# A change to a kernel

A Trainium2 kernel in raw Bass. Each change is traced through the code before it is run; then its result is given, and at the end why.

## The inputs

From the reference program:

~~~python
D_MODEL = 1024
BATCH = 1
SEQ = 1024
DEPTH = 1
DEC_BATCH = 1
DEC_SEQ = 64
PAST_LEN = 2048
CHUNK = 64
QBLOCK = 128
N_HEADS = 8
HEAD_DIM = 64
ATTN_W = N_HEADS * HEAD_DIM
CONV_CH = 512
CONV_W = 31
D_FF = 2816
FFN_CONV_W = 3
N_IN = 3 * ATTN_W + 2 * CONV_CH + 2 * D_MODEL
SPLITS = (ATTN_W, 2 * ATTN_W, 3 * ATTN_W, 3 * ATTN_W + CONV_CH,
          3 * ATTN_W + 2 * CONV_CH, 3 * ATTN_W + 2 * CONV_CH + D_MODEL)
EPS = 1e-6
kernel_name = "hybrid_stickbreak_conformer_convffn_stream_step"
_drawn_inputs = setup_inputs
def setup_inputs(seed: int = 0) -> dict:
    key = jax.random.key(seed)
    ks = jax.random.split(key, 32)
    f32 = jnp.float32
    nrm = lambda k, shape, s: jax.random.normal(k, shape, f32) * s
    gain = lambda k, shape: 1.0 + 0.02 * jax.random.normal(k, shape, f32)
    return {
        "x_prompt": nrm(ks[0], (BATCH, SEQ, D_MODEL), 1.0),
        "x_sample": nrm(ks[1], (DEC_BATCH, DEC_SEQ, D_MODEL), 1.0),
        "cache_sb_k": nrm(ks[2], (DEPTH, DEC_BATCH, PAST_LEN, N_HEADS, HEAD_DIM), 1.0),
        "cache_sb_v": nrm(ks[3], (DEPTH, DEC_BATCH, PAST_LEN, N_HEADS, HEAD_DIM), 1.0),
        "state_conv": nrm(ks[4], (DEPTH, DEC_BATCH, CONV_W - 1, CONV_CH), 0.5),
        "state_ffn_conv": nrm(ks[5], (DEPTH, DEC_BATCH, FFN_CONV_W - 1, 2 * D_FF), 1.0),
        "norm1_g": gain(ks[6], (DEPTH, D_MODEL)),
        "w_in": nrm(ks[7], (DEPTH, D_MODEL, N_IN), D_MODEL ** -0.5),
        "b_in": nrm(ks[8], (DEPTH, N_IN), 0.02),
        "q_norm_g": gain(ks[9], (DEPTH, HEAD_DIM)),
        "k_norm_g": gain(ks[10], (DEPTH, HEAD_DIM)),
        "w_attn_out": nrm(ks[11], (DEPTH, ATTN_W, D_MODEL), ATTN_W ** -0.5),
        "dw_w": nrm(ks[12], (DEPTH, CONV_W, CONV_CH), CONV_W ** -0.5),
        "dw_b": nrm(ks[13], (DEPTH, CONV_CH), 0.02),
        "cn_g": gain(ks[14], (DEPTH, CONV_CH)),
        "cn_b": nrm(ks[15], (DEPTH, CONV_CH), 0.02),
        "w_conv_out": nrm(ks[16], (DEPTH, CONV_CH, D_MODEL), CONV_CH ** -0.5),
        "b_conv_out": nrm(ks[17], (DEPTH, D_MODEL), 0.02),
        "w_out": nrm(ks[18], (DEPTH, D_MODEL, D_MODEL), D_MODEL ** -0.5),
        "norm2_g": gain(ks[19], (DEPTH, D_MODEL)),
        "w_up": nrm(ks[20], (DEPTH, D_MODEL, 2 * D_FF), D_MODEL ** -0.5),
        "ffn_dw_w": nrm(ks[21], (DEPTH, FFN_CONV_W, 2 * D_FF), FFN_CONV_W ** -0.5),
        "ffn_dw_b": nrm(ks[22], (DEPTH, 2 * D_FF), 0.02),
        "w_down": nrm(ks[23], (DEPTH, D_FF, D_MODEL), D_FF ** -0.5),
        "final_g": gain(ks[24], (D_MODEL,)),
    }
def setup_inputs(seed=0):
    import zlib
    import numpy as np
    out = dict(_drawn_inputs(seed))
    spreads = {}
    factors = {'q_norm_g': 53.983,
     'dw_b': 4.344,
     'cn_g': 7.491,
     'cn_b': 8.0,
     'b_conv_out': 5.238,
     'norm2_g': 2.804,
     'ffn_dw_b': 4.219,
     'final_g': 8.13}
    for name, (base, spread) in spreads.items():
        noise = np.random.default_rng([zlib.crc32(name.encode()), seed]).standard_normal(out[name].shape)
        drawn = base * np.exp(spread * noise) if base else spread * noise
        out[name] = __import__('jax').numpy.asarray(drawn.astype(out[name].dtype))
    for name, factor in factors.items():
        out[name] = (out[name] * factor).astype(out[name].dtype)
    return out
~~~

## The kernel

This version passes the check below. Parts that the changes do not touch are left out, as marked.

~~~python
from contextlib import ExitStack
import concourse.bass as bass
from concourse import mybir
from concourse.bass import ds
F32 = mybir.dt.float32
F32R = mybir.dt.float32r
BF16 = mybir.dt.bfloat16
ALU = mybir.AluOpType
ACT = mybir.ActivationFunctionType
AX_X = mybir.AxisListType.X
P = 128
D = 1024
SEQ, DEC, PAST = 1024, 64, 2048
T = SEQ + DEC
H, DH = 8, 64
AW = H * DH
CC, CW = 512, 31
# ... lines 18 to 24 left out
QB = 64
NB = T // QB
UCOLS = CW - 1 + T + CW - 1
U_SAMPLE = CW - 1 + SEQ
COUT = SEQ + CW - 1 + DEC
NSLOT = 5
def attention_units():
    units = []
    for i in range(SEQ // P):
# ... lines 34 to 36 left out
        for n, (a, b) in enumerate(spans):
            for hd in range(2):
                units.append((i, hd, a, b - a, n == 0, n == len(spans) - 1, None, 0 if n == 0 else None))
# ... lines 40 to 43 left out
UNITS = attention_units()
NU = len(UNITS)
ROUNDS = [tuple(range(u, min(u + 2, NU))) for u in range(0, NU, 2)]
NR = len(ROUNDS) + 2
PASTS = [u for u, x in enumerate(UNITS) if x[6] is not None]
# ... lines 49 to 56 left out
def build(nc, a, o, scr):
    ctx = ExitStack()
    with ctx:
        def sb(name, shape, dt=F32, c=ctx):
            return c.enter_context(nc.sbuf_tensor(name, shape, dt))
# ... lines 62 to 67 left out
        prm = sb("prm", [P, 88])
        dww = sb("dww", [P, 4, CW])
        ffw = sb("ffw", [P, FW, 44])
        epst = sb("epst", [P, 1])
        conv_state = sb("conv_state", [P, 4, CW - 1])
        ffn_state = sb("ffn_state", [P, 2, 44])
        PRM_BIN, PRM_DWB, PRM_CNG, PRM_CNB, PRM_BCO, PRM_FDB = 0, 24, 28, 32, 36, 44
        utail = sb("utail", [P, 4, 2 * (CW - 1)])
# ... lines 76 to 79 left out
        hhi = sb("hhi", [P, KT, T + DEC], F32R, hctx)
# ... lines 81 to 84 left out
        def gate_bias(g):
            at = PRM_BIN + 8 + KT * (g % 2) + g // 2
            return prm[:, at:at + 1]
        def later(n, least=1):
            return not isinstance(n, int) or n >= least
        def split_passes(x_hi, x_lo, y_hi, y_lo):
            return ((x_hi, y_hi), (x_hi, y_lo), (x_lo, y_hi))
# ... lines 92 to 98 stand in the diff
        hi_done, lo_done = sem("hi_done"), sem("lo_done")
        g_in2, b_in2 = sem("g_in2"), sem("b_in2")
        pj_ready, qkv_ev, stat_done = sem("pj_ready"), sem("qkv_ev"), sem("stat_done")
        main_added, stage_init = sem("main_added"), sem("stage_init")
        b_ev, a_ev, kv_out, v_copy, wt_ready = sem("b_ev"), sem("a_ev"), sem("kv_out"), sem("v_copy"), sem("wt_ready")
        gate_ev, gate_out2, c_out, o_out = sem("gate_ev"), sem("gate_out2"), sem("c_out"), sem("o_out")
# ... lines 105 to 112 left out
        def load_slot(sp, s, p, col):
# ... lines 114 to 116 left out
            sp.dma_start(wraw[:, s % 2, :].rearrange("p (k n) -> p k n", k=KT),
                         w_in[:, :, ds(col, P)]).then_inc(raw_in[s % 2], 16)
# ... lines 119 to 122 left out
        def load_bias(sp, p):
            sp.dma_start(bqkv[:, :].rearrange("p (x c) -> p x c", x=3),
                         a["b_in"][0, 0:3 * AW].rearrange("(x n) -> x n", x=3)[:, ds(P * p, P)]
# ... lines 126 to 130 left out
        def slot_hi(act, s, p):
# ... lines 132 to 136 left out
            act.activation(whi[:, s, :], wraw[:, s % 2, :], ACT.Copy).then_inc(hi_done, 1)
        def qkv_stats(act, p, t):
# ... lines 139 to 141 left out
            for g in range(4):
                ins = act.activation(junk[:, g, :], stage[:, t, DH * g:DH * g + DH], ACT.Square,
                                     accum_out=ssq[:, 4 * t + g:4 * t + g + 1])
            ins.then_inc(stat_done, 1)
        def qkv_evac(dve, p, t):
# ... lines 147 to 153 left out
            if t < NT - 1:
                dve.tensor_tensor(stage[:, t, :], PJ[t % 2][:, 0:3 * P], bqkv[:, :], ALU.add).then_inc(qkv_ev, 1)
                return
            y = stage[64:P, t, :]
            dve.wait_ge(stage_init, 1)
            dve.tensor_tensor(y, PJ[t % 2][0:64, 0:3 * P], bqkv[64:P, :], ALU.add).then_inc(main_added, 1)
            dve.wait_ge(main_added, p + 1)
            dve.tensor_tensor(y, PJ[t % 2][64:P, 0:3 * P], y, ALU.add).then_inc(qkv_ev, 1)
        def qkv_half(pe, p, t, half):
            if half == 0:
# ... lines 164 to 167 left out
                elif later(p):
                    pe.wait_ge(a_ev, 3 * p)
                    pe.wait_ge(b_ev, 3 * p)
            tok = slice(TOK[t], TOK[t] + P)
            for k in range(4 * half, 4 * half + 4):
                ws = slice(P * k, P * k + P)
                if t == NT - 1:
                    for n, w in enumerate((whi, wlo)):
# ... lines 176 to 178 left out
                for n, (x, w) in enumerate(split_passes(hhi, hlo, whi, wlo)):
# ... lines 180 to 183 left out
        with ExitStack() as c1:
# ... lines 185 to 192 left out
            dww_rows = sb("dww_rows", [CW, CC], c=c1)
            ffw_rows = sb("ffw_rows", [44, FW, P], c=c1)
            fst_rows = sb("fst_rows", [44, 2, P], c=c1)
            cst_rows = sb("cst_rows", [CW - 1, CC], c=c1)
# ... lines 197 to 207 left out
            def _(sp):
# ... lines 209 to 217 left out
                sp.dma_start(g1[:, :], a["norm1_g"][0:1, :].to_broadcast([P, D])).then_inc(g_in, 16)
# ... lines 219 to 226 left out
                rows = lambda ap, n: ap.rearrange("(r c) -> r c", r=n)
                sp.dma_start(prm_rows[0:24, :], rows(a["b_in"][0, 3 * AW:], 24)).then_inc(par_in, 16)
                sp.dma_start(prm_rows[24:28, :], rows(a["dw_b"][0], 4)).then_inc(par_in, 16)
                sp.dma_start(prm_rows[28:32, :], rows(a["cn_g"][0], 4)).then_inc(par_in, 16)
                sp.dma_start(prm_rows[32:36, :], rows(a["cn_b"][0], 4)).then_inc(par_in, 16)
                sp.dma_start(prm_rows[36:44, :], rows(a["b_conv_out"][0], 8)).then_inc(par_in, 16)
                sp.dma_start(prm_rows[44:88, :], rows(a["ffn_dw_b"][0], 44)).then_inc(par_in, 16)
                sp.dma_start(dww_rows[:, :], a["dw_w"][0]).then_inc(par_in, 16)
                sp.dma_start(ffw_rows[:, :, :], a["ffn_dw_w"][0].rearrange("w (r c) -> r w c", c=P)).then_inc(par_in, 16)
                sp.dma_start(fst_rows[:, :, :], a["state_ffn_conv"][0, 0].rearrange("w (r c) -> r w c", c=P)).then_inc(par_in, 16)
                sp.dma_start(cst_rows[:, :], a["state_conv"][0, 0]).then_inc(par_in, 16)
                for t in range(4, NT):
# ... lines 239 to 248 stand in the diff
            def _(pool):
                pool.memset(ident[:, :], 0.0).then_inc(maskf_done, 1)
                pool.memset(maskf[:, :, :], 0.0).then_inc(maskf_done, 1)
                pool.memset(epst[:, :], EPS).then_inc(maskf_done, 1)
                pool.memset(stage[0:64, NT - 1, :], 0.0).then_inc(stage_init, 1)
# ... lines 254 to 259 left out
                for half in range(2):
                    rows = slice(64 * half, 64 * half + 64)
                    pool.wait_ge(maskf_done, 5 + half)
                    pool.affine_select(out=maskf[rows, 1, :], in_=maskf[rows, 1, :], compare_op=ALU.is_gt,
# ... lines 264 to 267 left out
            def hi_parts(act, t):
                for j in range(2):
                    act.wait_ge(xt_ready, t + 1)
                    new = 64 if t == NT - 1 else 0
                    act.activation(hhi[:, 4 * j:4 * j + 4, TOK[t] + new:TOK[t] + P],
                                   XB[2 * (t % 2) + j][:, :].rearrange("p (k t) -> p k t", k=4)[:, :, new:],
                                   ACT.Copy).then_inc(h_hi_done, 1)
            def third_hi(act):
                act.wait_ge(raw2_in, 16)
                act.activation(whi[:, 2, :], wraw2[:, :], ACT.Copy).then_inc(hi_done, 1)
# ... lines 278 to 281 left out
            def _(act):
                act.wait_ge(maskf_done, 3)
                act.activation(sd[:, NT:NT + 1], epst[:, 0:1], ACT.Sqrt)
                for t in range(NT):
# ... lines 286 to 292 left out
                    act.activation(sd[:, t:t + 1], ss[:, t:t + 1], ACT.Sqrt, bias=epst[:, 0:1],
                                   scale=1.0 / D).then_inc(sd_done, 1)
# ... lines 295 to 309 left out
            def _(dve):
                def lo_parts(t):
                    for j in range(2):
                        dve.wait_ge(h_hi_done, 2 * t + j + 1)
                        new = 64 if t == NT - 1 else 0
                        if new:
                            dve.tensor_tensor(hhi[:, 4 * j:4 * j + 4, T:T + DEC],
# ... lines 317 to 323 left out
                def parameters():
# ... lines 325 to 329 left out
                    dve.tensor_copy(prm[:, :], b4[:, 0:88]).then_inc(par_done, 1)
                    dve.tensor_copy(ffw[:, :, :], b4[:, 88:220].rearrange("p (w r) -> p w r", w=3)).then_inc(par_done, 1)
                    dve.tensor_copy(ffn_state[:, :, :], b4[:, 220:308].rearrange("p (w r) -> p w r", w=2)).then_inc(par_done, 1)
                    dve.tensor_copy(dww[:, :, :], b5[:, 0:128].rearrange("p (k w) -> p k w", k=4)[:, :, 0:CW]).then_inc(par_done, 1)
                    dve.tensor_copy(conv_state[:, :, :],
                                    b5[:, 128:256].rearrange("p (k w) -> p k w", k=4)[:, :, 0:CW - 1]).then_inc(par_done, 1)
                dve.wait_ge(g_in, 16)
                for t in range(NT):
# ... lines 338 to 340 left out
                    dve.scalar_tensor_tensor(out=xt[:, t % 3, :], in0=xt[:, t % 3, :], scalar=rs[:, t:t + 1],
                                             in1=g1[:, :], op0=ALU.mult, op1=ALU.mult).then_inc(xn_done, 1)
# ... lines 343 to 359 left out
            def _(pe):
                def parameters():
# ... lines 362 to 368 left out
                    for k in range(4):
                        pe.transpose(b5[:, 32 * k:32 * k + CW], dww_rows[:, P * k:P * k + P], ident[0:CW, 0:CW])
                        mm = pe.transpose(b5[:, 128 + 32 * k:128 + 32 * k + CW - 1], cst_rows[:, P * k:P * k + P],
                                          ident[0:CW - 1, 0:CW - 1])
# ... lines 373 to 393 left out
        with ExitStack() as c2:
            vnew = sb("vnew", [P, NT, P], c=c2)
            kT = sb("kT", [P, T], c=c2)
            qT = sb("qT", [P, SEQ], c=c2)
            qs = sb("qs", [P, P], c=c2)
# ... lines 399 to 407 left out
            c_sb = sb("c_sb", [P, COUT], c=c2)
# ... lines 409 to 415 left out
            sdq_done, rsq_done, m1_done, norm_done = sem("sdq_done"), sem("rsq_done"), sem("m1_done"), sem("norm_done")
            bias_b_done = sem("bias_b_done")
            u_state, act_ev = sem("u_state"), sem("act_ev")
            z_ready, sig_done, scan_done, w_done = sem("z_ready"), sem("sig_done"), sem("scan_done"), sem("w_done")
            av_done, o_ev, tap_done = sem("av_done"), sem("o_ev"), sem("tap_done")
            ZB, WB, OB = bank[2:4], bank[4:6], bank[6:8]
# ... lines 422 to 426 left out
            def dealt(carried, own):
                out = [[] for _ in range(NR)]
                for p in range(PAIRS):
                    taps = [(p - 1, CW - sum(carried[p]) + k) for k in range(sum(carried[p]))]
                    taps += [(p, k) for k in range(sum(own[p]))]
                    assert sum(own[p]) + (sum(carried[p + 1]) if p < PAIRS - 1 else 0) == CW
# ... lines 433 to 435 left out
                        taps = taps[n:]
                return out
            TAPS = dealt([[0, 0, 0, 0, 0, 0, 0, 0, 0, 0, 0, 0, 0, 0, 0, 0, 0],
                          [0, 0, 0, 0, 0, 0, 0, 0, 0, 0, 0, 0, 0, 0, 0, 0, 0],
# ... lines 440 to 448 stand in the diff
            def _(sp):
                def load_past(p, j, kv):
                    x = j % 3 if kv == "k" else j % 2
                    if kv == "k" and j == 3:
# ... lines 453 to 468 left out
                    sp.dma_start(dst[:, x, :, :], src[:, 4 * (3 - j):4 * (3 - j) + 4, ds(P * p, P)]
                                 ).then_inc(s_in[x], 16)
                def store_kv(p):
                    sp.wait_ge(norm_done, 3 * p + 3)
                    for x, name in ((1, "k"), (2, "v")):
                        dst = o[f"{name}_prompt"][0, 0].rearrange("(t r) h d -> r t (h d)", r=P)
                        sp.dma_start(dst[:, :, ds(P * p, P)], stage[:, 0:NT - 1, P * x:P * x + P]).then_inc(kv_out, 16)
                        dst = o[f"{name}_sample"][0, 0].rearrange("t h d -> t (h d)")
                        sp.dma_start(dst[:, ds(P * p, P)], stage[64:P, NT - 1, P * x:P * x + P]).then_inc(kv_out, 16)
                def store_c(p):
                    sp.wait_ge(tap_done, CW * p + CW)
                    dst = scr["c"][ds(p, 1)].rearrange("a p t -> (a p) t")
                    sp.dma_start(dst[:, 0:SEQ], c_sb[:, 0:SEQ]).then_inc(c_out, 16)
                    sp.dma_start(dst[:, SEQ:T], c_sb[:, U_SAMPLE:COUT]).then_inc(c_out, 16)
                def store_o(p):
                    sp.wait_ge(o_ev, 3 * p + 3)
                    sp.dma_start(scr["o"][ds(p, 1)].rearrange("a p t -> (a p) t"), o_sb[:, :]).then_inc(o_out, 16)
# ... lines 486 to 532 left out
            def _(pool):
                pool.memset(qs[:, :], 0.0).then_inc(init_done, 1)
                pool.memset(sn[:, :, 512:513], 1.0).then_inc(init_done, 1)
                pool.memset(u[:, :, 0:CW - 1], 0.0).then_inc(init_done, 1)
            @block.scalar
            def _(act):
                def b_evac(p, c):
# ... lines 540 to 542 left out
                    if later(need):
                        act.wait_ge(a_ev, need)
                    act.wait_ge(bias_b_done, p + 1)
                    act.activation(sigb[:, 0:c1_ - c0], PJ[(9 + 2 * c) % 2][:, 0:c1_ - c0], ACT.Sigmoid,
                                   bias=bias_b[:, :]).then_inc(b_ev, 1)
                def state(p):
                    if later(p, 2):
                        act.wait_ge(tap_done, CW * (p - 1))
                    act.activation(u[:, ds(p % 2, 1), U_SAMPLE:U_SAMPLE + CW - 1].rearrange("p a t -> p (a t)"),
                                   conv_state[:, ds(p, 1), :].rearrange("p a t -> p (a t)"), ACT.Copy).then_inc(u_state, 1)
                def tails(p):
                    act.wait_ge(a_ev, 3 * p + 3)
                    act.wait_ge(u_state, 3 * p + 1)
                    for x, first in enumerate((SEQ, UCOLS - (CW - 1))):
                        act.activation(utail[:, ds(p, 1), (CW - 1) * x:(CW - 1) * (x + 1)].rearrange("p a t -> p (a t)"),
                                       u[:, ds(p % 2, 1), first:first + CW - 1].rearrange("p a t -> p (a t)"),
                                       ACT.Copy).then_inc(u_state, 1)
# ... lines 560 to 565 stand in the diff
                        act.wait_ge(av_done, NU * (p - 1) + PASTS[0])
                    act.activation(vnew[:, :, :], stage[:, :, 2 * P:3 * P], ACT.Copy).then_inc(v_copy, 1)
                def qk_evac(p, n):
                    act.wait_ge(wt_ready, NWT * p + n + 1)
                    if later(p):
                        act.wait_ge(z_ready, NU * p)
                    j, b = n % 3, WB[n % 2]
# ... lines 573 to 582 stand in the diff
                    act.wait_ge(z_ready, NU * p + s + 1)
                    if s >= 2:
                        act.wait_ge(scan_done, NU * p + s - 1)
                    elif later(p):
                        act.wait_ge(scan_done, NU * p)
# ... lines 588 to 590 left out
                    act.activation(sn[:, s % 2, 512 - n:512], z, ACT.Sigmoid, scale=-DH ** -0.5)
                    act.activation(sg[:, s % 4, 0:n], z, ACT.Sigmoid, scale=DH ** -0.5).then_inc(sig_done, 1)
                def w_evac(p, s):
# ... lines 594 to 598 left out
                    act.activation(wT[:, s % 2, 0:n], WB[WT_JOBS.index(f"w{s}") % 2][:, 0:n], ACT.Copy).then_inc(act_ev, 1)
                def past_evac(p, j):
# ... lines 601 to 604 left out
                    act.activation(kTpast[:, j % 2, :], WB[n % 2][:, :], ACT.Copy).then_inc(act_ev, 1)
                def o_evac(p, g):
# ... lines 607 to 610 left out
                    if g < 2:
                        act.activation(o_sb[:, 512 * g:512 * g + 512], OB[g][:, :], ACT.Copy).then_inc(o_ev, 1)
                        return
                    for hd in range(2):
                        r = slice(DH * hd, DH * hd + DH)
                        ins = act.activation(o_sb[r, SEQ:T], OB[0][r, QB * hd:QB * hd + QB], ACT.Copy)
                    ins.then_inc(o_ev, 1)
                def gate_evac(n):
# ... lines 619 to 627 left out
                    act.activation(gst2[:, g % 3, c0:c1_], PJ[n % 2][:, 0:c1_ - c0], ACT.Sigmoid,
                                   bias=gate_bias(g)).then_inc(gate_ev, 1)
# ... lines 630 to 635 left out
                        past_evac(p, j)
                    if r in (7, 15):
                        o_evac(p, r // 8)
                    if r == 1:
                        tails(p)
# ... lines 641 to 646 stand in the diff
                            qkv_stats(act, p + 1, r - 1)
                        if r == 10:
                            roots(p + 1)
                        if r in B_EVAC_ROUND:
                            b_evac(p + 1, B_EVAC_ROUND[r])
# ... lines 652 to 657 left out
                    b_evac(p + 1, 2)
                    for n in (4, 5):
                        qk_evac(p + 1, n)
                    o_evac(p, 2)
                    copy_v(p + 1)
# ... lines 663 to 668 stand in the diff
                            gate_evac(r - 1)
                        if r == 15:
                            gate_evac(13)
                        if r in (5, 8, 11, 14):
                            slot_hi(act, r // 3 - 1, 5)
# ... lines 674 to 692 left out
            def _(dve):
                def next_bias(p):
                    if later(p):
                        dve.wait_ge(b_ev, 3 * p)
                    bias = prm[:, ds(PRM_BIN + 4 + p, 1)]
                    dve.tensor_tensor(bias_b[:, :], bias, bias, ALU.max).then_inc(bias_b_done, 1)
                def a_evac(p, c):
# ... lines 700 to 702 left out
                    if c == 0 and later(p, 2):
                        dve.wait_ge(u_state, 3 * (p - 1))
                        dve.wait_ge(tap_done, CW * (p - 1))
                    bias = prm[:, ds(PRM_BIN + p, 1)]
                    parts = [(c0, c1_)] if c1_ <= SEQ else [(c0, SEQ), (SEQ, c1_)]
                    for x0, x1 in parts:
                        at = x0 + (CW - 1 if x0 < SEQ else 2 * (CW - 1))
                        ins = dve.scalar_tensor_tensor(
                            out=u[:, ds(p % 2, 1), at:at + x1 - x0].rearrange("p a t -> p (a t)"),
                            in0=PJ[(10 + 2 * c) % 2][:, x0 - c0:x1 - c0], scalar=bias, in1=sigb[:, x0 - c0:x1 - c0],
                            op0=ALU.add, op1=ALU.mult)
# ... lines 714 to 731 stand in the diff
                        if later(p):
                            dve.wait_ge(m1_done, 3 * p)
                        dve.reciprocal(rsq[:, :], sdq[:, :]).then_inc(rsq_done, 1)
                        dve.wait_ge(rsq_done, p + 1)
                        dve.wait_ge(qkv_ev, NT * p + NT)
                        if isinstance(p, int) and p == 0:
                            dve.wait_ge(g_in2, 64)
                    t0 = 3 * third
                    x = stage[:, t0:t0 + 3, 0:2 * P].rearrange("p t (g d) -> p t g d", d=DH)
# ... lines 741 to 748 stand in the diff
                    dve.wait_ge(sig_done, NU * p + s + 1)
                    x = sn[:, s % 2, 512 - n:513][:, ::-1]
                    if s >= 2 or later(p):
                        dve.wait_ge(w_done, NU * p + max(s - 1, 0))
                    init = 1.0 if first else run[:, back % 3, 512 - UNITS[back][3]:513 - UNITS[back][3]]
                    dve.tensor_tensor_scan(run[:, s % 3, 512 - n:513][:, ::-1], x, x, init, ALU.mult,
                                           ALU.min).then_inc(scan_done, 1)
                    dve.wait_ge(scan_done, NU * p + s + 1)
                    dve.tensor_tensor(sg[:, s % 4, 0:n], sg[:, s % 4, 0:n], run[:, s % 3, 513 - n:513],
                                      ALU.mult).then_inc(w_done, 1)
# ... lines 759 to 801 left out
            def _(pe):
# ... lines 803 to 807 left out
                def ab_half(p, n, half):
                    if half == 0:
# ... lines 810 to 815 left out
                        else:
                            pe.wait_ge(a_ev, 3 * p + n // 2)
                    c0, c1_ = CHUNKS[n // 2]
                    slot = 3 + n % 2
                    for k in range(4 * half, 4 * half + 4):
                        ws = slice(P * k, P * k + P)
                        for i, (w, x) in enumerate(split_passes(whi, wlo, hhi, hlo)):
# ... lines 823 to 826 left out
                def qk_transposes(p, n):
                    if n == 0:
                        pe.wait_ge(norm_done, 3 * p + 3)
# ... lines 830 to 832 left out
                    for i, t in enumerate(tiles):
                        mm = pe.transpose(WB[n % 2][:, P * i:P * i + P], stage[:, t, P * x:P * x + P], ident[:, :])
                    mm.then_inc(wt_ready, 1)
                def gate_half(n, half):
                    g, c = n // 3, n % 3
                    c0, c1_ = CHUNKS[c]
                    if half == 0:
                        if c == 0:
                            pe.wait_ge(lo_done, 5 * 4 + g + 1)
                        if n < 2:
                            pe.wait_ge(a_ev, 3 * PAIRS)
# ... lines 844 to 846 left out
                    for k in range(4 * half, 4 * half + 4):
                        ws = slice(P * k, P * k + P)
                        for i, (w, x) in enumerate(split_passes(whi, wlo, hhi, hlo)):
# ... lines 850 to 860 left out
                def scores(p, r):
# ... lines 862 to 872 left out
                    for c in range(n // step):
                        for u in ROUNDS[r]:
                            hd = UNITS[u][1]
                            rows, cols = slice(DH * hd, DH * hd + DH), slice(step * c, step * c + step)
                            mm = pe.matmul(ZB[u % 2][:, cols], qT[rows, P * i:P * i + P],
                                           kT[rows, k0 + cols.start:k0 + cols.stop], start=True, stop=True)
                            if cols.stop == n and UNITS[u][7] is None:
                                mm.then_inc(z_ready, 1)
                def masks(r):
                    for u in units_of(r):
                        n, hd, mask = UNITS[u][3], UNITS[u][1], UNITS[u][7]
                        if hd is not None and mask is not None:
                            pe.matmul(ZB[u % 2][:, n - P:n], identb[:, :], maskb[:, mask, :], start=False, stop=True,
                                      skip_group_check=True).then_inc(z_ready, 1)
                def sample_scores(p, s):
                    i, _, k0, n, first, last, past, mask = UNITS[s]
                    if past is None:
                        keys = kT[:, k0:k0 + n]
# ... lines 891 to 894 left out
                    mm = pe.matmul(ZB[s % 2][:, 0:n], qs[:, :], keys, start=True, stop=True)
# ... lines 896 to 906 left out
                def outputs(p, r):
                    i, hd, _, _, first = UNITS[ROUNDS[r][0]][0:5]
# ... lines 909 to 922 left out
                    for b in range(nb):
                        for u in ROUNDS[r]:
                            rows = slice(DH * UNITS[u][1], DH * UNITS[u][1] + DH)
# ... lines 926 to 1019 left out
        def send_out_weights(sp, sems, n, parity, k, i):
            if k < 2:
                send_raw(sp, sems, n, parity, [w[:, :, ds(P * (2 * i + k), P)] for w in w_ac])
            else:
                rows = w_out[:, ds(2 * i + k - 2, 1), :].rearrange("p k n -> p (k n)")
                send_raw(sp, sems, n, parity, [rows[:, 0:512], rows[:, 512:D]])
        def send_ffn_weights(sp, sems, n, parity, what, i):
            if what < 4:
                send_raw(sp, sems, n, parity, k_halves(w_up, FF * (what % 2) + P * (2 * i + what // 2)))
            else:
                rows = w_down[:, ds(2 * i + what - 4, 1), :].rearrange("p k n -> p (k n)")
                send_raw(sp, sems, n, parity, [rows[:, 0:512], rows[:, 512:D]])
        def make_hi(act, sems, raw_count, n, parity, dst):
            act.wait_ge(sems[0][parity], 32 * raw_count)
            act.activation(dst, wraw[:, parity, :], ACT.Copy).then_inc(sems[1], 1)
# ... lines 1035 to 1037 left out
        with ExitStack() as c3:
# ... lines 1039 to 1055 left out
            def _(sp):
                sp.wait_ge(gate_ev, 15)
                sp.dma_start(scr["gate"][4], gst2[:, 1, :]).then_inc(gate_out2, 16)
                sp.wait_ge(c_out, 32 * PAIRS)
# ... lines 1060 to 1102 left out
            def _(act):
                def gate_evac(j):
# ... lines 1105 to 1109 left out
                    act.activation(gst[:, g % 2, c0:c1_], bank[j % 4][:, 0:c1_ - c0], ACT.Sigmoid,
                                   bias=gate_bias(g + 5)).then_inc(g_ev, 1)
# ... lines 1112 to 1117 left out
                def roots():
                    for c, (c0, c1_) in enumerate(CHUNKS):
                        act.wait_ge(var_ready, c + 1)
                        act.activation(crs[:, c0:c1_], bank[4 + c][:, 0:c1_ - c0], ACT.Sqrt,
                                       bias=epst[:, 0:1]).then_inc(csd_done, 1)
                def sigmoids(c):
# ... lines 1124 to 1129 left out
                    for m in range(4):
                        ins = act.activation(csig[:, m, 0:c1_ - c0], craw[:, m, c0:c1_], ACT.Sigmoid,
                                             scale=prm[:, PRM_CNG + m:PRM_CNG + m + 1],
                                             bias=prm[:, PRM_CNB + m:PRM_CNB + m + 1])
                    ins.then_inc(csig_done, 1)
                def c_hi(c):
                    c0, c1_ = CHUNKS[c]
                    act.wait_ge(cact_done, c + 1)
                    act.activation(chi[:, :, c0:c1_], craw[:, :, c0:c1_], ACT.Copy).then_inc(chi_done, 1)
                slot_hi(act, 4, 5)
                for j in range(3 * (NG - 5)):
                    gate_evac(j)
                    if j in (2, 4):
# ... lines 1143 to 1145 left out
                        act.activation(ctail[:, CC * x:CC * x + CC], bank[7][0:CW - 1, :], ACT.Copy).then_inc(tail_done, 1)
# ... lines 1147 to 1163 left out
            def _(dve):
                def sum_channels(c, src, out, half_done, done):
                    n = CHUNKS[c][1] - CHUNKS[c][0]
                    dve.tensor_tensor(csq[:, 0:2, 0:n], src[:, 0:2], src[:, 2:4], ALU.add).then_inc(half_done, 1)
                    dve.wait_ge(half_done, c + 1)
                    dve.tensor_tensor(out, csq[:, 0, 0:n], csq[:, 1, 0:n], ALU.add).then_inc(done, 1)
# ... lines 1170 to 1182 left out
                for c, (c0, c1_) in enumerate(CHUNKS):
# ... lines 1184 to 1187 left out
                    dve.tensor_tensor(x, x, crs[:, c0:c1_].unsqueeze(1).to_broadcast([P, 4, c1_ - c0]),
                                      ALU.mult).then_inc(cn_done, 1)
                for c, (c0, c1_) in enumerate(CHUNKS):
                    dve.wait_ge(csig_done, c + 1)
                    dve.wait_ge(cn_done, c + 1)
                    for m in range(4):
                        ins = dve.tensor_scalar(craw[:, m, c0:c1_], craw[:, m, c0:c1_],
                                                prm[:, PRM_CNG + m:PRM_CNG + m + 1], prm[:, PRM_CNB + m:PRM_CNB + m + 1],
                                                ALU.mult, ALU.add)
                    ins.then_inc(caff_done, 1)
                    dve.wait_ge(caff_done, c + 1)
                    dve.tensor_tensor(craw[:, :, c0:c1_], craw[:, :, c0:c1_], csig[:, :, 0:c1_ - c0],
                                      ALU.mult).then_inc(cact_done, 1)
# ... lines 1201 to 1253 left out
        def sample_down_add(dve, d, i, down_ready, down_ev, main_added, joined, banks=(4, 5, 6, 7)):
# ... lines 1255 to 1259 left out
            if joined:
                dve.tensor_tensor(y, b[0:DEC, :], y, ALU.add).then_inc(down_ev, 1)
                return
            dve.tensor_tensor(y, b[0:DEC, :], y, ALU.add).then_inc(main_added, 1)
            dve.wait_ge(main_added, 2 * i + half + 1)
            dve.tensor_tensor(y, b[DEC:P, :], y, ALU.add).then_inc(down_ev, 1)
# ... lines 1266 to 1282 left out
        def down_add(dve, d, i, down_ready, down_ev, banks=(4, 5, 6, 7)):
# ... lines 1284 to 1288 left out
            dve.tensor_tensor(y, bank[banks[d % len(banks)]][:, :], y, ALU.add).then_inc(down_ev, 1)
# ... lines 1290 to 1295 left out
        with ExitStack() as c4:
# ... lines 1297 to 1306 left out
            def _(sp):
# ... lines 1308 to 1316 left out
                def load_x1(part):
                    t0, t1 = 3 * part, min(3 * part + 3, NT - 1)
                    sp.dma_start(x1[:, t0:t1, :], a["x_prompt"][0].rearrange("(t p) n -> p t n", p=P)[:, t0:t1, :]
                                 ).then_inc(x1_in, 16)
                    if part == 2:
                        sp.dma_start(x1[0:DEC, NT - 1, :], a["x_sample"][0]).then_inc(x1_in, 16)
# ... lines 1323 to 1343 left out
            def _(pool):
                def round_(i, slots):
                    for j in range(2):
                        for c, (c0, c1_) in enumerate(CHUNKS):
                            pool.wait_ge(m_hi_done, 6 * i + 3 * j + c + 1)
                            end = min(c1_, SEQ)
                            ins = pool.tensor_tensor(mlo[:, j, c0:end], mixa[:, (3 * j + c) % 2, 0:end - c0],
                                                     mhi[:, j, c0:end].bitcast(F32), ALU.subtract)
                            if end < c1_:
                                ins = pool.tensor_tensor(mlo_sample[:, j, :], mixa[:, (3 * j + c) % 2, end - c0:c1_ - c0],
                                                         mhi[:, j, SEQ:T].bitcast(F32), ALU.subtract)
                            ins.then_inc(m_lo_done, 1)
# ... lines 1356 to 1361 left out
            def _(act):
                for m in range(4):
                    act.wait_ge(o_in[m], 16)
                for c0, c1_ in CHUNKS:
                    for m in (0, 2):
                        act.activation(ohi[:, m:m + 2, c0:c1_], oraw[:, O_AT[m]:O_AT[m] + 2, c0:c1_],
                                       ACT.Copy).then_inc(o_hi_done, 1)
# ... lines 1369 to 1374 left out
                def round_(i, slots):
                    for j in range(2):
                        for c, (c0, c1_) in enumerate(CHUNKS):
# ... lines 1378 to 1380 left out
                            act.activation(mhi[:, j, c0:c1_], mixa[:, (3 * j + c) % 2, 0:c1_ - c0],
                                           ACT.Copy).then_inc(m_hi_done, 1)
# ... lines 1383 to 1389 left out
            def _(dve):
                def mix(i, j, c):
# ... lines 1392 to 1399 left out
                    dve.scalar_tensor_tensor(out=mixc[:, x, 0:n], in0=bank[b % 4][:, 0:n],
                                             scalar=prm[:, ds(PRM_BCO + 2 * i + j, 1)], in1=gch[:, c, 1, 0:n],
                                             op0=ALU.add, op1=ALU.mult).then_inc(ac_ev, 1)
                    dve.wait_ge(ac_ready, 12 * i + b + 2)
                    dve.tensor_tensor(mixa[:, x, 0:n], bank[(b + 1) % 4][:, 0:n], gch[:, c, 0, 0:n],
                                      ALU.mult).then_inc(ac_ev, 1)
                    dve.wait_ge(ac_ev, 12 * i + b + 2)
                    dve.tensor_tensor(mixa[:, x, 0:n], mixa[:, x, 0:n], mixc[:, x, 0:n], ALU.add).then_inc(mix_done, 1)
# ... lines 1408 to 1468 left out
        with ExitStack() as c5:
# ... lines 1470 to 1487 left out
            with ExitStack() as c5a:
# ... lines 1489 to 1498 left out
                def _(sp):
                    sp.dma_start(gain[:, :], a["norm2_g"][0:1, :].to_broadcast([P, D])).then_inc(s5["gain_in"], 16)
# ... lines 1501 to 1503 left out
                def rows(t):
                    return DEC if t == NT - 1 else P
                def hi_parts5(act, t):
                    for j in range(2):
                        act.wait_ge(s5["xt5_ready"], t + 1)
                        act.activation(h2hi[:, 4 * j:4 * j + 4, P * t:P * t + rows(t)],
                                       XB[2 * (t % 2) + j][:, :].rearrange("p (k t) -> p k t", k=4)[:, :, 0:rows(t)],
                                       ACT.Copy).then_inc(s5["h2_hi"], 1)
                @block.scalar
                def _(act):
                    def prepare(k):
                        make_hi(act, raw4, 2 * LAST + k // 2 + 1, 4 * LAST + k, k % 2, whi[:, FIRST_FFN[k][0], :])
                    for t in range(NT):
# ... lines 1517 to 1526 left out
                        act.activation(sd5[r, t:t + 1], ss5[r, t:t + 1], ACT.Sqrt, bias=epst[r, 0:1],
                                       scale=1.0 / D).then_inc(s5["sd5_done"], 1)
# ... lines 1529 to 1534 left out
                def _(dve):
# ... lines 1536 to 1546 left out
                    for t in range(NT):
# ... lines 1548 to 1553 left out
                        dve.scalar_tensor_tensor(out=xn[r, t % 2, :], in0=x1[r, t, :], scalar=rs5[r, t:t + 1],
                                                 in1=gain[r, :], op0=ALU.mult, op1=ALU.mult).then_inc(s5["xn5_done"], 1)
# ... lines 1556 to 1591 left out
            with ExitStack() as c5b:
# ... lines 1593 to 1623 left out
                def _(sp):
# ... lines 1625 to 1633 left out
                    for t in range(NT):
# ... lines 1635 to 1637 left out
                        else:
                            sp.dma_start(o["y_sample"][0], yst[0:DEC, t % 2, :]).then_inc(y_out[t % 2], 16)
# ... lines 1640 to 1652 left out
                def _(act):
                    def copy_up(i, tau, c):
# ... lines 1655 to 1662 left out
                        for x0, x1_, sh in pieces(c):
                            ins = act.activation(up[:, x, x0 + sh + 2:x1_ + sh + 2],
# ... lines 1665 to 1680 left out
                    def g_hi(i, j, c):
# ... lines 1682 to 1684 left out
                        for x0, x1_, sh in pieces(c):
                            n0 = sh - NCH[c][0]
                            ins = act.activation(ghi[:, j, x0:x1_], cvv[:, (3 * j + c) % 2, x0 + n0:x1_ + n0], ACT.Copy)
# ... lines 1688 to 1721 left out
                    for t in range(NT):
# ... lines 1723 to 1728 left out
                        act.activation(sd5[r, at], ss5[r, at], ACT.Sqrt, bias=epst[r, 0:1],
                                       scale=1.0 / D).then_inc(fsd_done, 1)
# ... lines 1731 to 1736 left out
                def _(dve):
# ... lines 1738 to 1774 left out
                    def g_lo(i, j, c):
                        dve.wait_ge(g_hi_done, 6 * i + 3 * j + c + 1)
                        for x0, x1_, sh in pieces(c):
                            n0 = sh - NCH[c][0]
                            to = mlo[:, j, x0:x1_] if x0 < SEQ else mlo_sample[:, j, :]
                            ins = dve.tensor_tensor(to, cvv[:, (3 * j + c) % 2, x0 + n0:x1_ + n0],
# ... lines 1781 to 1904 left out
~~~

## The check

Each version is built for the chip and then run in the instruction-level simulator with its race detector on. The run must end, and the outputs must be finite and agree with the reference within bounds. A version can fail by a data race, a semaphore race, a deadlock, NaN or inf, wrong values, a read of memory that it has not written, or a refusal by the build. The simulator fills memory that was never written with NaN and refuses most reads of bytes that still belong to an earlier tile.

## Change 1, to the kernel above

~~~diff
--- before.py
+++ after.py
@@ -92,7 +92,7 @@
         qctx = ctx.enter_context(ExitStack())
         stage = sb("stage", [P, NT, 3 * P], c=qctx)
         bqkv = sb("bqkv", [P, 3 * P], c=qctx)
-        gqk = sb("gqk", [P, 2 * P], c=qctx)
+        gk, gq = sb("gk", [P, P], c=qctx), sb("gq", [P, 1], c=qctx)
         ssq = sb("ssq", [P, NT * 4], c=qctx)
         junk = sb("junk", [P, 4, DH], BF16, qctx)
         raw_in = [sem(f"raw_in{i}") for i in range(2)]
@@ -239,10 +239,10 @@
                     load_x(t)
                     if t in (5, 6):
                         load_ab(sp, t - 5, 0)
-                for x, name in enumerate(("q_norm_g", "k_norm_g")):
-                    for hd in range(2):
-                        sp.dma_start(gqk[:, P * x + DH * hd:P * x + DH * hd + DH],
-                                     a[name][0:1, :].to_broadcast([P, DH])).then_inc(g_in2, 16)
+                for hd in range(2):
+                    rows = slice(DH * hd, DH * hd + DH)
+                    sp.dma_start(gk[:, rows], a["k_norm_g"][0:1, :].to_broadcast([P, DH])).then_inc(g_in2, 16)
+                    sp.dma_start(gq[rows, :], a["q_norm_g"].rearrange("a d -> d a")).then_inc(g_in2, 16)
                 load_qkv(sp, 0, 1)
                 load_qkv(sp, 1, 1)
             @block.gpsimd
@@ -440,9 +440,9 @@
                           [0, 0, 0, 0, 0, 0, 0, 0, 0, 0, 0, 0, 0, 0, 0, 0, 0],
                           [0, 0, 0, 0, 0, 0, 0, 0, 0, 0, 0, 0, 0, 0, 0, 0, 0]],
                          [[3, 2, 1, 1, 3, 2, 2, 2, 3, 2, 0, 0, 0, 0, 1, 3, 6],
-                          [0, 3, 3, 1, 3, 3, 2, 2, 2, 2, 1, 0, 0, 0, 1, 3, 5],
-                          [0, 3, 3, 2, 3, 2, 3, 2, 2, 2, 0, 0, 0, 0, 1, 3, 5],
-                          [0, 3, 3, 3, 3, 3, 2, 2, 3, 1, 3, 3, 2, 0, 0, 0, 0]])
+                          [0, 0, 3, 3, 3, 3, 3, 2, 3, 2, 1, 0, 0, 0, 1, 3, 4],
+                          [0, 0, 3, 3, 3, 3, 3, 3, 2, 2, 0, 0, 0, 0, 1, 3, 5],
+                          [0, 0, 3, 3, 3, 3, 3, 3, 3, 2, 3, 3, 2, 0, 0, 0, 0]])
             gst2 = stage[:, :, :].rearrange("p t n -> p (t n)")[:, 0:3 * T].rearrange("p (r t) -> p r t", r=3)
             block = c2.enter_context(nc.Block())
             @block.sync
@@ -560,6 +560,13 @@
                 def roots(p):
                     act.wait_ge(stat_done, NT * p + NT)
                     act.activation(sdq[:, :], ssq[:, :], ACT.Sqrt, bias=epst[:, 0:1], scale=1.0 / DH).then_inc(sdq_done, 1)
+                def first_tap(p):
+                    act.wait_ge(a_ev, 3 * p + 3)
+                    if p:
+                        act.wait_ge(c_out, 32 * p)
+                    act.wait_ge(u_state, 3 * p + 1)
+                    act.activation(c_sb[:, :], u[:, p % 2, 0:COUT], ACT.Identity, bias=prm[:, PRM_DWB + p:PRM_DWB + p + 1],
+                                   scale=dww[:, p, 0:1]).then_inc(tap_done, 1)
                 def copy_v(p):
                     act.wait_ge(qkv_ev, NT * p + NT)
                     if later(p):
@@ -573,10 +580,15 @@
                     if n == 5:
                         for hd in range(2):
                             r = slice(DH * hd, DH * hd + DH)
-                            ins = act.activation(qs[r, QB * hd:QB * hd + QB], b[r, P - DEC:P], ACT.Copy)
+                            ins = act.activation(qs[r, QB * hd:QB * hd + QB], b[r, P - DEC:P], ACT.Copy, scale=gq[r, :])
                     else:
                         t0, b0, n_ = (512 * j, 0, 512) if j < 2 else (SEQ, P - DEC, DEC)
-                        ins = act.activation((kT if n < 3 else qT)[:, t0:t0 + n_], b[:, b0:b0 + n_], ACT.Copy)
+                        if n < 3:
+                            ins = act.activation(kT[:, t0:t0 + n_], b[:, b0:b0 + n_], ACT.Copy)
+                        else:
+                            if p == 0:
+                                act.wait_ge(g_in2, 64)
+                            ins = act.activation(qT[:, t0:t0 + n_], b[:, b0:b0 + n_], ACT.Copy, scale=gq[:, :])
                     ins.then_inc(act_ev, 1)
                 def sig(p, s):
                     n = UNITS[s][3]
@@ -641,6 +653,8 @@
                 def window(p):
                     for r in range(NR):
                         attention(p, r)
+                        if r == (2 if p else 0):
+                            first_tap(p)
                         if r in (0, 1):
                             slot_hi(act, 3 + r, p + 1)
                         if 1 <= r <= NT:
@@ -663,6 +677,8 @@
                 def last_window():
                     for r in range(NR):
                         attention(3, r)
+                        if r == 2:
+                            first_tap(3)
                         if r in (0, 1):
                             slot_hi(act, 3 + r, 4)
                         if 1 <= r <= 13:
@@ -714,18 +730,12 @@
                     ins.then_inc(a_ev, 1)
                 def tap(p, k):
                     if k == 0:
-                        dve.wait_ge(a_ev, 3 * p + 3)
-                        dve.wait_ge(u_state, 3 * p + 1)
-                        if later(p):
-                            dve.wait_ge(c_out, 32 * p)
+                        return
                     x = u[:, ds(p % 2, 1), k:k + COUT].rearrange("p a t -> p (a t)")
                     w = dww[:, ds(p, 1), k:k + 1].rearrange("p a t -> p (a t)")
-                    if k == 0:
-                        dve.tensor_scalar(c_sb[:, :], x, w, prm[:, ds(PRM_DWB + p, 1)], ALU.mult, ALU.add).then_inc(tap_done, 1)
-                    else:
-                        dve.wait_ge(tap_done, CW * p + k)
-                        dve.scalar_tensor_tensor(out=c_sb[:, :], in0=x, scalar=w, in1=c_sb[:, :], op0=ALU.mult,
-                                                 op1=ALU.add).then_inc(tap_done, 1)
+                    dve.wait_ge(tap_done, CW * p + k)
+                    dve.scalar_tensor_tensor(out=c_sb[:, :], in0=x, scalar=w, in1=c_sb[:, :], op0=ALU.mult,
+                                             op1=ALU.add).then_inc(tap_done, 1)
                 def norm(p, third):
                     if third == 0:
                         dve.wait_ge(sdq_done, p + 1)
@@ -741,8 +751,8 @@
                     dve.tensor_tensor(x, x, rsq[:, 4 * t0:4 * t0 + 12].rearrange("p (t g) -> p t g", g=4).unsqueeze(3)
                                       .to_broadcast([P, 3, 4, DH]), ALU.mult).then_inc(m1_done, 1)
                     dve.wait_ge(m1_done, 3 * p + third + 1)
-                    y = stage[:, t0:t0 + 3, 0:2 * P]
-                    dve.tensor_tensor(y, y, gqk[:, :].unsqueeze(1).to_broadcast([P, 3, 2 * P]), ALU.mult).then_inc(norm_done, 1)
+                    y = stage[:, t0:t0 + 3, P:2 * P]
+                    dve.tensor_tensor(y, y, gk[:, :].unsqueeze(1).to_broadcast([P, 3, P]), ALU.mult).then_inc(norm_done, 1)
                 def weights(p, s):
                     i, hd, _, n, first = UNITS[s][0:5]
                     back = s - (1 if hd is None else 2)
~~~

### Trace

**Step 1. The hunks in order.**
- Buffers: `gqk` [P, 256] becomes `gk` [P, 128] and `gq` [P, 1], which is 508 bytes per partition less before padding.
- Loads: four DMAs on `g_in2`, two into `gk` column halves and two into `gq` partition halves.
- Tap table: rows 1 to 3 of `own` change.
- `first_tap(p)` is new on ScalarE. It reads `u`, `prm` and `dww`, writes `c_sb`, and increments `tap_done`.
- `qk_evac`: the `qT` and `qs` copies gain `scale=gq`, and there is a `g_in2` wait at `p == 0`.
- `window` and `last_window` call `first_tap` in round 0 (p = 0) or round 2.
- DVE `tap`: k = 0 returns at once, and its three waits go.
- `norm`: the gain multiply covers only stage columns 128:256, with `gk`.

**Step 2. Does `g_in2` still reach 64, and is each gain byte written?** Two trips of `hd` issue two DMAs each, so 4 × 16 = 64, matching `wait_ge(g_in2, 64)` in `norm` and in `qk_evac`. For hd = 0, `gk[:, 0:64]` and `gq[0:64, :]` are filled; for hd = 1, `gk[:, 64:128]` and `gq[64:128, :]`. The source `a["q_norm_g"].rearrange("a d -> d a")` is [64, 1], the shape of the destination. It moves 4-byte runs, which is slow but legal.

**Step 3. Is moving the q gain past the transpose the same arithmetic?** Stage columns 0:128 are two heads of 64, so after `pe.transpose` partition 64·hd + d holds head hd, dimension d. `gq` at that partition is `q_norm_g[d]`. Jobs n = 3 and 4 (j = 0, 1) write `qT[:, 0:512]` and `qT[:, 512:1024]` with the scale; n = 5 writes `qs` rows 0:64 and 64:128 with `gq[r, :]`, on the same partitions as input and output. Jobs n = 0 to 2 write `kT` unscaled, and k already has `gk`. `store_kv` stores only x = 1 and 2, so no output takes the ungained q. Values agree.

**Step 4. Is the scale operand legal and ordered?** The Trainium skill's ScalarE page allows scale as an immediate or a per-partition pointer whichever table is read, so a [P, 1] fp32 SBUF scale is ordinary; Copy gets no pointer bias. At p = 0, jobs 3 and 4 wait for 64. Job 5 has no wait of its own, but the printed order is `for n in (4, 5)` for later pairs; the prologue order is left out. Later pairs never see `gq` rewritten.

**Step 5. Does PE still see normalised q?** The q columns are last written by the op that increments `m1_done`. DVE then has `wait_ge(m1_done, 3 * p + third + 1)` before the gain op, which increments `norm_done`. PE waits `norm_done, 3 * p + 3`, so the q write is covered transitively. The broadcast `gk[:, :].unsqueeze(1).to_broadcast([P, 3, P])` matches `y` at [P, 3, 128].

**Step 6. Do the table rows still sum to 31?**
- Row 0: 21 through the tenth entry, then 1 + 3 + 6, giving 31.
- Row 1: 15 + 2 + 3 + 2 + 1 = 23, plus 8, giving 31.
- Row 2: 18 + 2 + 2 = 22, plus 9, giving 31.
- Row 3: 21 + 2 = 23, plus 3 + 3 + 2, giving 31.

Each row has 17 entries and the carried rows are zero, so `assert sum(own[p]) + ... == CW` holds. Tap 0 still takes a place in the table but does nothing on DVE.

**Step 7. Did the removed waits survive?** The old k = 0 tap waited `a_ev, 3p+3`, `u_state, 3p+1` and, for later p, `c_out, 32p`. `first_tap` makes all three. DVE's k = 1 waits `tap_done, CW * p + 1`, which only ScalarE's increment can supply, so the waits pass on. For k = 30 the read ends at column 30 + 1118 = 1148 = `UCOLS`, in bounds.

**Step 8. Can two engines on `tap_done` make a semaphore race?** For p = 0: ScalarE makes 1, then DVE makes 2 to 31, each after waiting for the one before. SP waits 31, stores, and `c_out` reaches 32. `first_tap(1)` waits for that 32, then makes 32; DVE's k = 1 waits 32. For p = 3 it waits `c_out` 96 and makes 94. The increments form one chain, and the overwrite of `c_sb` follows both completed DMAs at their full counts.

**Step 9. Could ScalarE and DVE now wait on each other?** In round 0 of p = 0, `sig` for units 0 and 1 has no scan wait, so ScalarE reaches `first_tap(0)`. That needs `a_ev` 3. The old DVE tap sat in round 0 and waited for its own engine's `a_ev` 3, so the third `a_evac` precedes it on DVE. For p = 1, round 2 handles units 4 and 5; `sig(5)` needs `scan_done` NU + 4, meaning units 0 to 3, which belong to rounds 0 and 1. DVE has no taps in those rounds now, so nothing there waits for `first_tap(1)`. The `c_out` of 32 depends on the 31st tap of pair 0, in window 0. SP's position for `store_c` is left out, but pair 1 previously stalled DVE for it as early as round 1.

**Step 10. Does the new ScalarE read meet an unfinished write of `u`?** Columns 30 to 1053 come from `a_evac` (waited). Columns 1054 to 1083 come from `state` on ScalarE, waited by `u_state` 3p+1. Columns 0 to 29 come from Pool's memset, third on `init_done`. `first_tap` has no wait on that. The DVE tap formerly read those bytes without one in its own body, so DVE's wait lies in left-out lines. If it precedes the `a_evac` calls, `a_ev` carries it; otherwise ScalarE's own wait must reach 3, or another engine's increment that ScalarE waits for must carry it. This point stays open.

**Step 11. Indexing by a Python number.** `u[:, p % 2, 0:COUT]`, `dww[:, p, 0:1]` and `if p:` need p as an int, while neighbours use `ds(p, 1)`. The caller of `window` is left out. `TAPS` differs per pair, and `last_window` passes 3, which suits unrolled calls. With ints, each operand is [P, n] or [P, 1]. Identity takes both pointer scale and bias and computes w·u + b, the old tap 0.

**Step 12. Reuse of `u`.** `a_evac(p)` and `state(p)` wait `tap_done, CW * (p - 1)`, a count that includes ScalarE's tap of pair p − 2. Closed there.

**Step 13. Weighing.** No printed line gives a certain fault. The riskiest new access is ScalarE's read and write in `first_tap`. Its `a_ev`, `u_state` and `c_out` waits close all but the memset columns, whose ordering rests on unseen init waits. A race there, or a loop-variable index, is possible but not shown. The forecast is a pass.

Verdict before the run: it passes the check (chance of passing: 77 in 100).

### Result

The version passed the check. It also gave the right result on a Trainium2 chip.

## Why change 1 passed

A near version failed with a data race:

~~~text
RaceCondition: Single-core race (core 0)
READ(c_sb) without proper synchronization with prior op WRITE(c_sb) which is Activation instruction #99, but this READ is only synchronized with Activation instructions through #98.
Prior Instruction I-955 : ACT Activation wait:S[u_state]>=1 out=[dt.float32@c_sb_set:[[1118, 128], [1, 1118]]] in=[dt.float32@u_set:[[2296, 128], [1, 1118]], dt.float32@prm_set+24:[[88, 128], [1, 1]], dt.float32@dww_set:[[124, 128], [1, 1]], 0] func=ActivationFunctionType.Identity  update:S[tap_done]++1
[cut]
~~~

From that version to this one:

~~~diff
--- before.py
+++ after.py
@@ -730,4 +730,6 @@
                     ins.then_inc(a_ev, 1)
                 def tap(p, k):
+                    if k == 0:
+                        return
                     x = u[:, ds(p % 2, 1), k:k + COUT].rearrange("p a t -> p (a t)")
                     w = dww[:, ds(p, 1), k:k + 1].rearrange("p a t -> p (a t)")
~~~

The riskiest point is the hand-over of `c_sb` from ScalarE, which now makes tap 0, to DVE, which adds taps 1 to 30 in place.

`first_tap` keeps the old tap's waits on `a_ev`, `u_state` and `c_out`, and its `activation` increments `tap_done`. DVE's first real tap runs `dve.wait_ge(tap_done, CW * p + k)` with k = 1. That count, 1 for pair 0 and 32 for pair 1, is reached only after ScalarE's write. The order holds because `if k == 0:` / `return` drops DVE's tap 0, which the table still deals out.

The near version lacks that return. `tap(0, 0)` then waits for `tap_done` of 0, which is met at once, and its `scalar_tensor_tensor` reads `in1=c_sb[:, :]`. The message says a read of `c_sb` is synchronised only through Activation #98, while the write is #99. I-955, with function Identity, input `u_set` and an update of `tap_done`, is `first_tap(0)`. The reader is cut from the message; it is likely DVE's tap 0.

The rule, that a read of another engine's write must be synchronised with that engine's instructions through the write itself (here Activation #99, not only #98), comes from the message, with the counts from the code. That tap 0 would also be added twice is not run.

The trace in hindsight. Step 7 decided it: DVE's k = 1 waits for 31p + 1, which ScalarE must supply, and step 8 carries the chain on (1, then 31, `c_out` 32, then 32; pair 3 makes 94). Step 1 recorded the early return, but the trace did not test what its absence would do.

Step 4's doubt about job 5 closes in printed lines: `norm` waits `g_in2` 64 at p = 0, PE waits `norm_done`, and `qk_evac` waits `wt_ready`.

Steps 9, 10 and 11 leaned on left-out lines: SP's place for `store_c`, the `init_done` waits, and the caller of `window`. The pass settles these for the simulator. Step 10 also left out sample columns 1084 to 1117, which `a_evac` writes and `a_ev` covers.

To carry over. When the first step of an in-place accumulation moves to another engine, check that the old engine skips that step and that its next wait needs a count only the moved write can supply. A wait of `CW * p + k` at k = 0 does not cover that write.
